# A change to a kernel

A Trainium2 kernel in raw Bass. Each change is traced through the code before it is run; then its result is given, and at the end why.

## The inputs

From the reference program:

~~~python
D_MODEL = 2048
BATCH = 1
SEQ = 256
DEPTH = 2
CHUNK = 64
N_MIXERS = 2
N_A = (DEPTH + N_MIXERS - 1) // N_MIXERS
N_B = DEPTH // N_MIXERS
NORM_EPS = 1e-6
SGU_BLOCK = 128
SGU_WIDTH = 2 * D_MODEL
SGU_GROUPS = 16
SGU_GROUP_DIM = SGU_WIDTH // SGU_GROUPS
MLA_HEADS = 16
Q_LORA_RANK = 448
KV_LORA_RANK = 512
QK_NOPE_DIM = 128
QK_ROPE_DIM = 64
V_HEAD_DIM = 128
MLA_WIDTH = MLA_HEADS * V_HEAD_DIM
ROPE_THETA = 10000.0
Q_BLOCK = 128
DEPTH_2 = 1
HG_HEADS = 8
HG_KDIM = 128
HG_VDIM = 128
HG_QF = HG_HEADS * HG_KDIM
HG_WIDTH = HG_HEADS * HG_VDIM
HG_CHUNK = 64
AT_HEADS = 16
AT_KV_HEADS = 2
AT_HEAD_DIM = 64
AT_GROUP = AT_HEADS // AT_KV_HEADS
AT_WIDTH = AT_HEADS * AT_HEAD_DIM
AT_KV_WIDTH = AT_KV_HEADS * AT_HEAD_DIM
WINDOW = 128
BLOCK = 128
D_FF = 4 * D_MODEL
EPS = 1e-6
SPLIT_SIZES = (HG_QF, HG_QF, HG_WIDTH, HG_WIDTH, AT_WIDTH, AT_KV_WIDTH, AT_KV_WIDTH, D_MODEL, D_MODEL)
D_IN = sum(SPLIT_SIZES)
_drawn_inputs = setup_inputs
def setup_inputs(seed=0):
    out = dict(first_inputs(seed))
    for name, value in second_inputs(seed + 1).items():
        if name != "x":
            out[name + "_2"] = value
    return out
def setup_inputs(seed=0):
    import zlib
    import numpy as np
    out = dict(_drawn_inputs(seed))
    spreads = {}
    factors = {'ada_b': 2.765,
     'sgu_norm_g': 5.411,
     'sgu_b_s': 4.506,
     'mla_q_norm_g': 7.779,
     'mla_kv_norm_g': 3.465,
     'q_norm_2': 3.831,
     'k_norm_2': 5.216,
     'sinks_2': 27.317}
    for name, (base, spread) in spreads.items():
        noise = np.random.default_rng([zlib.crc32(name.encode()), seed]).standard_normal(out[name].shape)
        drawn = base * np.exp(spread * noise) if base else spread * noise
        out[name] = __import__('jax').numpy.asarray(drawn.astype(out[name].dtype))
    for name, factor in factors.items():
        out[name] = (out[name] * factor).astype(out[name].dtype)
    return out
~~~

## The kernel

This version passes the check below. Parts that the changes do not touch are left out, as marked.

~~~python
from contextlib import ExitStack, contextmanager
import concourse.bass as bass
import numpy as np
from concourse import mybir
ALU = mybir.AluOpType
ACT = mybir.ActivationFunctionType
F32 = mybir.dt.float32
F32R = mybir.dt.float32r
BF16 = mybir.dt.bfloat16
U32 = mybir.dt.uint32
AX = mybir.AxisListType.X
P = 128
T = 2
S = 256
D = 2048
KT = D // P
W2 = 4096
NB = 512
EPS = 1e-6
RAWS = 4
CHUNKS = 4
CW = 1024
AHEAD = 3
LAND = 80
# ... lines 25 to 27 left out
C_ID, C_TRI, C_ROPE, C_MASK, C_DIST, C_SLOPE, C_END = 0, 128, 256, 512, 896, 1280, 1296
A_C, A_PRE, A_POST, A_MIX, A_FFN, A_KVG, A_ROWS = 0, 16, 48, 80, 96, 112, 116
# ... lines 30 to 50 left out
    def __init__(self, base=0):
        self.base, self.each, self.turn = base, 0, None
    def at(self, more=0):
        v = self.base + more
        return v if self.turn is None else self.turn * self.each + v
# ... lines 56 to 58 left out
        self.raw, self.chunk, self.acc, self.stg, self.tg, self.ada, self.nrm, self.dv, self.ac, self.po, self.head, self.swa, self.hg, self.sq, self.kept, self.bsq, self.sums = self.by.values()
# ... lines 60 to 69 left out
        c.turn, c.base = None, start[k] + n_turns * c.each
ADA_HEAD = 8
# ... lines 72 to 106 left out
def build(nc, d, out):
    ctx = ExitStack()
    with ctx:
        def sb(name, shape, dt=F32):
            return ctx.enter_context(nc.sbuf_tensor(name, shape, dt))
        def sem(name):
            return ctx.enter_context(nc.semaphore(name))
        cst = sb("cst", [P, C_END])
        va, vb = sb("va", [P, A_ROWS]), sb("vb", [P, B_ROWS])
        mod = sb("mod", [P, 2, 48])
        cond = sb("cond", [P, KT])
        hscale = sb("hscale", [P, KT])
# ... lines 119 to 121 left out
        ss, var, sd, rstd = (sb(k, [P, T]) for k in ("ss", "var", "sd", "rstd"))
        bss = sb("bss", [P, T, 4])
        xss = sb("xss", [P, T, 4])
        early = sb("early", [P, 1])
        cnt = sb("cnt", [P, T, 8, 6])
        agg, nmr = sb("agg", [P, 2 * T]), sb("nmr", [P, T])
        tick = sb("tick", [P, RAWS + 1])
        a_hi = ctx.enter_context(nc.sbuf_tensor("a_hi", [P, KT, S], F32R, align_bytes=2 * CW))
        a_lo = ctx.enter_context(nc.sbuf_tensor("a_lo", [P, KT, S], F32R, align_bytes=2 * CW))
# ... lines 131 to 135 left out
        raw = sb("raw", [P, RAWS, 2 * CW])
        stage = sb("stage", [P, T, NB])
        tf = sb("tf", [P, 2, NB])
        acc, acc_s, acc_b = sb("acc", [P, NB]), sb("acc_s", [P, NB]), sb("acc_b", [P, NB])
        with nc.sbuf_tensor("ws", [P, 16, P], F32) as ws, nc.sbuf_tensor("wt", [P, 16, P], F32) as wt, \
                nc.sbuf_tensor("gain", [P, W2], F32) as gain:
            xt = gain[:, :].rearrange("p (k s) -> p k s", k=KT)
        with ExitStack() as over:
            def ov(name, shape):
                return over.enter_context(nc.sbuf_tensor(name, shape, F32))
# ... lines 146 to 158 left out
            nrm = ov("nrm", [P, 3, T, 18])
            w_nm, w_sum, w_es, w_rec = (ov(k, [P, T]) for k in ("w_nm", "w_sum", "w_es", "w_rec"))
            h_n = ov("h_n", [P, 3, T])
        b_hi = ctx.enter_context(nc.sbuf_tensor("b_hi", [P, KT, S], F32R, align_bytes=2 * CW))
        b_lo = ctx.enter_context(nc.sbuf_tensor("b_lo", [P, KT, S], F32R, align_bytes=2 * CW))
# ... lines 164 to 178 left out
        m_t2 = tf[:, 0, 0:S]
        ident = cst[:, C_ID:C_ID + P]
        tri = cst[:, C_TRI:C_TRI + P]
        ps = ctx.enter_context(nc.psum_tensor("ps", [P, 8, NB], F32))
        landed = [sem(f"raw_landed{k}") for k in range(RAWS)]
        raw_free, hi_ready, lo_ready, chunk_used = (sem(k) for k in ("raw_free", "hi_ready", "lo_ready", "chunk_used"))
        acc_free, stage_free = sem("acc_free"), sem("stage_free")
        small_landed, x_landed, gain_landed, rows_landed = (sem(k) for k in ("small_landed", "x_landed", "gain_landed", "rows_landed"))
        set_up = sem("set_up")
        vec_turned, vec_kept, cond_ready = sem("vec_turned"), sem("vec_kept"), sem("cond_ready")
        ada_acc, ada_summed, ada_kept = sem("ada_acc"), sem("ada_summed"), sem("ada_kept")
        t_turned, t_kept, t_hi, t_lo = (sem(k) for k in ("t_turned", "t_kept", "t_hi", "t_lo"))
        n_ss, n_var, n_sd, n_rstd, n_out = (sem(k) for k in ("n_ss", "n_var", "n_sd", "n_rstd", "n_out"))
        v_ready, ln_done, sp_turned, sp_kept, sp_mixed, vm_act, vm_vec = (sem(k) for k in ("v_ready", "ln_done", "sp_turned", "sp_kept", "sp_mixed", "vm_act", "vm_vec"))
        gain_cols, gate_rows, x_updated = sem("gain_cols"), sem("gate_rows"), sem("x_updated")
        dv_step, po_step = sem("dv_step"), sem("po_step")
        c_ready, kr_kept = sem("c_ready"), sem("kr_kept")
        m_qn_kept, m_kn_kept, m_v_kept, m_roped, m_scored, m_maxed, m_exped, m_turned, m_ptk, m_pv, m_rcp, m_out = (
            sem(k) for k in ("m_qn_kept", "m_kn_kept", "m_v_kept", "m_roped", "m_scored", "m_maxed", "m_exped", "m_turned", "m_ptk", "m_pv", "m_rcp", "m_out"))
        y_ready = sem("y_ready")
        q_cur, w_scored, w_maxed, w_exped, w_turned, w_ptk, w_pv, w_rcp, w_out = (
            sem(k) for k in ("q_cur", "w_scored", "w_maxed", "w_exped", "w_turned", "w_ptk", "w_pv", "w_rcp", "w_out"))
        h_in, h_fg, h_log, h_turned, h_cumk, h_diff, h_exp, h_prod, h_amm, h_am, h_ktk, h_upd, h_st, h_om, h_sq, h_v1, h_sd1, h_done = (
            sem(f"h_{k}") for k in ("in", "fg", "log", "turned", "cumk", "diff", "exp", "prod", "amm", "am", "ktk", "upd", "st", "om", "sq", "v1", "sd1", "done"))
        q_ss, q_sd, q_normed, q_turned, q_kept = (sem(k) for k in ("q_ss", "q_sd", "q_normed", "q_turned", "q_kept"))
        stored, ws_landed, ln_scaled = sem("stored"), sem("ws_landed"), sem("ln_scaled")
        vu_done = sem("vu_done")
        block_sq, gate_kept, y_gated = sem("block_sq"), sem("gate_kept"), sem("y_gated")
        half_done, x_done = sem("half_done"), sem("x_done")
# ... lines 208 to 220 stand in the diff
        def whole(kts=4, width=NB):
            return lambda s: s[:, 0:kts * width].rearrange("p (k n) -> p k n", k=kts)
        def sp_block(sp, n, w, col, k0=0, slabs=4, ada=None, half=0):
            for g in range(slabs):
                load(sp, n, (whole(), kslab(w, k0 + g, col), LAND))
                if ada is not None and g % 2:
                    load(sp, n, (whole(), kslab(ada[0], 2 * half + g // 2, ada[1]), LAND))
        def sp_pairs(sp, n, w, col, n_turns, k0=0, slabs=4, ada=None):
            per = 8 * slabs // 4 + (4 if ada is not None else 0)
            with turns(sp, n, n_turns, raw=per) as i:
                for b in range(2):
                    a = None if ada is None else (ada[0], i * NB + ada[1])
                    sp_block(sp, n, w, i * (2 * NB) + (col + b * NB), k0, slabs, a, b)
        @block.sync
        def _(sp):
            n = Counts()
            sp.wait_ge(set_up, 2)
            sp.dma_start(cst[:, :], d["constants"]).then_inc(small_landed, 16)
            ra, rb = tf[:, 0, 0:P], tf[:, 0, P:2 * P]
# ... lines 240 to 250 left out
            for place, source in small:
                sp.dma_start(place, source).then_inc(small_landed, 16)
# ... lines 253 to 283 left out
            def head_parts(kind, i, e):
# ... lines 285 to 289 left out
                if kind == "z":
                    k0, col = i % 8 * 2, 1024 + i // 8 * NB
                    return [(lambda s: s[:, e * CW:(e + 1) * CW].rearrange("p (k n) -> p k n", k=2), wk[:, k0:k0 + 2, col:col + NB])]
                col, k0 = i // 2 * 1024, i % 2 * 2
# ... lines 294 to 327 left out
            for b in range(3):
                sp.wait_ge(stage_free, 2 + STAGED - 8 + 2 * (b + 1))
                sp.dma_start(o[:, :, b * NB:(b + 1) * NB], x[:, :, b * NB:(b + 1) * NB]).then_inc(stored, 16)
            for t, at in ((0, slice(D - NB, D)), (1, slice(D - NB, D - NB // 2))):
                sp.wait_ge(x_done, t + 1)
                sp.dma_start(o[:, t, at], x[:, t, at]).then_inc(stored, 16)
            sp.wait_ge(stored, 6 * 16)
        def hi_next(act, n, ahead=AHEAD):
# ... lines 336 to 340 left out
            act.wait_ge(landed[r % RAWS], here)
            act.wait_ge(chunk_used, n.chunk.at(ahead + 1))
            nc.scalar.activation(hi[:, q % CHUNKS, :], raw[:, r % RAWS, q % 2 * CW:(q % 2 + 1) * CW],
                                 ACT.Copy).then_inc(hi_ready, 1)
# ... lines 345 to 349 left out
        def act_result(act, n, dst, func=ACT.Copy, aset=None, width=NB, normed=False):
            act.wait_ge(chunk_used, n.chunk.at(CHUNKS))
            if normed:
                act.wait_ge(n_rstd, n.nrm.base)
            for t in range(T):
# ... lines 355 to 358 left out
                nc.scalar.activation(to, ps[:, 2 * s + t, 0:width], func, scale=rstd[:, t:t + 1] if normed else 1.0).then_inc(acc_free, 1)
# ... lines 360 to 362 left out
        def mla_out(act, h):
            act.wait_ge(m_pv, 1 + h + 1)
            act.wait_ge(m_rcp, h + 1)
            for t in range(T):
                nc.scalar.activation(v[:, t, D + h * P:D + (h + 1) * P], ps[:, 5, t * P:(t + 1) * P], ACT.Copy,
                                     scale=m_rec[:, t:t + 1]).then_inc(m_out, 1)
# ... lines 369 to 416 left out
        def act_squares(act, n, src, ready=None):
            for t in range(T):
                if ready is not None:
                    act.wait_ge(x_updated, ready + t + 1)
                one = src(t)
                if n.sq.base or t:
                    act.wait_ge(n_ss, n.sq.base + t)
                nc.scalar.activation(junk[:, 0:one.shape[-1]], one, ACT.Square, accum_out=ss[:, t:t + 1]).then_inc(n_ss, 1)
            n.sq.base += 2
        def act_root(act, n):
            act.wait_ge(n_var, n.nrm.base + 1)
            if n.nrm.base:
                act.wait_ge(n_rstd, n.nrm.base)
            nc.scalar.activation(sd[:, :], var[:, :], ACT.Sqrt).then_inc(n_sd, 1)
            n.nrm.base += 1
        def act_split(act, n, groups, dst, w=P, scale=None, modulated=False, fresh=False, bank=4):
            for g in range(groups):
                if modulated:
                    n.kept.base += 1
                    act.wait_ge(t_kept, n.kept.base)
                    source = tf[0:w, n.tg.base % 2, :]
                else:
                    act.wait_ge(t_turned, n.tg.base + 1)
                    source = ps[0:w, bank + n.tg.base % 2, :]
                if g == 0 and not fresh:
                    act.wait_ge(chunk_used, n.chunk.base + CHUNKS)
                if scale is None:
                    ins = nc.scalar.activation(dst[0:w, 2 * g:2 * g + 2, :], source.rearrange("p (k s) -> p k s", k=2), ACT.Copy)
                else:
                    for e in range(2):
                        ins = nc.scalar.activation(dst[0:w, 2 * g + e, :], source[:, e * S:(e + 1) * S], ACT.Copy, scale=scale(2 * g + e))
                ins.then_inc(t_hi, 1)
                n.tg.base += 1
        def act_tile_root(act, n, t):
            act.wait_ge(n_var, n.nrm.base + 1)
            act.wait_ge(n_rstd, n.nrm.base)
            nc.scalar.activation(sd[:, t:t + 1], var[:, t:t + 1], ACT.Sqrt).then_inc(n_sd, 1)
            n.nrm.base += 1
# ... lines 455 to 464 left out
        def act_pair(act, n, i, t, p, layer):
            act.wait_ge(t_turned, n.tg.base + 1)
            to = slice(t * P, (t + 1) * P)
            for e in range(2):
                k, bank = 2 * p + e, ps[:, 4 + i % 4, e * P:(e + 1) * P]
                if layer is None:
                    ins = nc.scalar.activation(a_hi[:, k, to], bank, ACT.Copy, scale=va[:, A_MIX + k:A_MIX + k + 1])
                else:
                    if i >= 4 and e == 0:
                        act.wait_ge(t_lo, n.tg.base - 3)
                    ins = nc.scalar.activation(turned_x[:, i % 4, e, :], bank, ACT.Identity,
                                               bias=mod[:, layer, k:k + 1], scale=hscale[:, k:k + 1])
            if layer is not None:
                ins.then_inc(t_kept, 1)
                n.kept.base += 1
                act.wait_ge(t_kept, n.kept.base)
                ins = nc.scalar.activation(a_hi[:, 2 * p:2 * p + 2, to], turned_x[:, i % 4, :, :], ACT.Copy)
            ins.then_inc(t_hi, 1)
            n.tg.base += 1
        @block.scalar
        def _(act):
# ... lines 486 to 512 stand in the diff
                    act.wait_ge(centred, 1)
                for t in range(T):
                    piece = v[:, t, g * NB:(g + 1) * NB]
                    nc.scalar.activation(piece, piece, ACT.Identity, bias=nmr[:, t:t + 1], scale=rstd[:, t:t + 1]).then_inc(ln_scaled, 1)
            def gelu(j):
                for t in range(T):
                    act.wait_ge(stage_free, 2 + PARTIAL - 2 * PHASE_W + 2 * j + t + 1)
                    place = v[:, t, j * NB:(j + 1) * NB] if j < 8 else y[:, t, (j - 8) * NB:(j - 7) * NB]
                    nc.scalar.activation(place, place, ACT.Gelu).then_inc(rounded, 1)
            hi_next(act, n, 0)
            modulated(0)
            for k in range(1, AHEAD):
                hi_next(act, n, k)
            for p in range(PHASES):
                for j in range(PHASE_W):
# ... lines 528 to 530 left out
                    if p < 3 and j == 9:
                        modulated(p + 1)
# ... lines 533 to 596 left out
            act.wait_ge(scales, 5)
# ... lines 598 to 626 left out
            def keys_kept():
                act.wait_ge(chunk_used, n.chunk.base + 1 + CHUNKS)
                for e in range(2):
                    nc.scalar.activation(m_kn[:, e * NB:(e + 1) * NB], ps[:, e, :], ACT.Copy).then_inc(m_kn_kept, 1)
            def values_kept(g):
                act.wait_ge(m_pv, 1 + 4 * g)
                for t in range(T):
                    nc.scalar.activation(m_v[:, t, :], ps[:, t, :], ACT.Copy).then_inc(m_v_kept, 1)
            def query_kept():
                nc.scalar.activation(m_qn, ps[:, 4, 0:S], ACT.Copy).then_inc(m_qn_kept, 1)
# ... lines 637 to 730 left out
            def head_roots(k):
                h0, h1 = QK_HEADS[k]
                act.wait_ge(q_ss, k + 1)
                nc.scalar.activation(nrm[:, 1, :, h0:h1], nrm[:, 0, :, h0:h1], ACT.Sqrt).then_inc(q_sd, 1)
# ... lines 735 to 741 left out
            def mixed_turn(half, i, first=False, last=False):
                for e in range(2):
# ... lines 744 to 754 left out
                    for t in range(T):
                        nc.scalar.activation(y[:, t, bass.ds(i * P + (1024 + half * 512 + e * 64), 64)],
                                             ps[:, 6, t * 64:(t + 1) * 64], ACT.Copy, scale=w_rec[:, t:t + 1]).then_inc(w_out, 1)
# ... lines 758 to 765 left out
                nc.scalar.activation(h_v[:, :, :], part(2), ACT.Copy).then_inc(acc_free, 2)
# ... lines 767 to 771 left out
                nc.scalar.activation(h_cum[:, :], ps[:, 5, 0:S], ACT.Copy).then_inc(h_cumk, 1)
                act.wait_ge(h_diff, n.hg.at(1))
                nc.scalar.activation(h_e[:, 0, :], h_d[:, 0, :], ACT.Exp).then_inc(h_exp, 1)
                nc.scalar.activation(h_e[:, 1, :], h_d[:, 0, :], ACT.Exp, scale=-1.0).then_inc(h_exp, 1)
                nc.scalar.activation(h_e[:, 2, :], h_cum[:, :], ACT.Exp).then_inc(h_exp, 1)
                nc.scalar.activation(h_e[:, 3, :], h_d[:, 1, :], ACT.Exp, scale=-1.0).then_inc(h_exp, 1)
                act_steps(act, n, 3)
                act.wait_ge(h_amm, n.hg.at(1))
                nc.scalar.activation(h_kt[:, :, :], ps[:, 7, 0:S].rearrange("p (t c) -> p t c", t=T), ACT.Copy).then_inc(h_ktk, 1)
# ... lines 781 to 803 left out
            gained = lambda g: act_split(act, n, 1, b_hi[:, 2 * g:2 * g + 2, :], fresh=True,
                                         scale=lambda k: va[:, A_FFN + 2 * g + k:A_FFN + 2 * g + k + 1])
# ... lines 806 to 867 left out
        def raw_done(dve, n):
            k = n.raw.base % RAWS
            nc.vector.memset(tick[:, k:k + 1], 0.0).then_inc(raw_free, 1)
            n.raw.base += 1
# ... lines 872 to 875 left out
        def ada_sum(dve, n, a, out=acc, chains=(ps[:, 6, :], acc_b[:, :])):
            k = n.raw.base % RAWS
            here = LAND * (n.raw.base // RAWS + 1)
            if n.raw.turn is not None:
                here = n.raw.turn * (LAND // RAWS * n.raw.each) + here
            dve.wait_ge(landed[k], here)
            for j in range(4):
                w, c = raw[:, k, j * NB:(j + 1) * NB], cond[:, 4 * a + j:4 * a + j + 1]
                to = chains[j % 2]
                if a or j >= 2:
                    dve.wait_ge(dv_step, n.dv.at(-1))
                    ins = nc.vector.scalar_tensor_tensor(out=out[:, :] if a == j == 3 else to, in0=w, scalar=c, in1=to, op0=ALU.mult, op1=ALU.add)
                else:
                    if n.sums.base:
                        dve.wait_ge(ada_acc, n.sums.at())
                    ins = nc.vector.tensor_scalar(to, w, c, None, ALU.mult)
                ins.then_inc(dv_step, 1)
                n.dv.base += 1
            if a == 3:
                dve.wait_ge(dv_step, n.dv.at())
                nc.vector.tensor_tensor(out[:, :], chains[0], out[:, :], ALU.add).then_inc(ada_acc, 1)
# ... lines 897 to 903 stand in the diff
            for s in range(k):
                if not last or s < k - AHEAD:
                    lo_next(dve, n)
                if ada and n.chunk.base % 4 == 0:
                    ada_sum(dve, n, n.chunk.base // 4 % 4)
                n.chunk.base += 1
        def dve_root(dve, n, width):
            nc.vector.tensor_scalar(var[:, :], ss[:, :], 1.0 / width, EPS, ALU.mult, ALU.add).then_inc(n_var, 1)
            dve.wait_ge(n_sd, n.nrm.base + 1)
            nc.vector.reciprocal(rstd[:, :], sd[:, :]).then_inc(n_rstd, 1)
            n.nrm.base += 1
            dve.wait_ge(n_rstd, n.nrm.base)
# ... lines 916 to 924 left out
        def dve_split(dve, n, groups, hi_to, lo_to, w=P, scale=None, bank0=4):
            for g in range(groups):
# ... lines 927 to 929 left out
                if scale is None:
                    ins = nc.vector.tensor_tensor(lo_to[0:w, k:k + 2, :], bank.rearrange("p (k s) -> p k s", k=2),
                                                  hi_to[0:w, k:k + 2, :].bitcast(F32), ALU.subtract)
                else:
                    for e in range(2):
                        ins = nc.vector.scalar_tensor_tensor(out=lo_to[0:w, k + e, :], in0=bank[:, e * S:(e + 1) * S], scalar=scale(k + e),
                                                             in1=hi_to[0:w, k + e, :].bitcast(F32), op0=ALU.mult, op1=ALU.subtract)
                ins.then_inc(t_lo, 1)
                n.tg.base += 1
        def dve_split_modulated(dve, n, groups, hi_to, lo_to, scale, shift):
            def rest(g):
                dve.wait_ge(t_hi, g + 1)
                k = 2 * (g - first)
                nc.vector.tensor_tensor(lo_to[:, k:k + 2, :], tf[:, g % 2, :].rearrange("p (k s) -> p k s", k=2),
                                        hi_to[:, k:k + 2, :].bitcast(F32), ALU.subtract).then_inc(t_lo, 1)
            first = n.tg.base
            for g in range(first, first + groups):
                dve.wait_ge(t_turned, g + 1)
                if g >= 2:
                    dve.wait_ge(t_lo, g - 1)
# ... lines 950 to 953 left out
                ins.then_inc(t_kept, 1)
# ... lines 955 to 969 left out
        def norm_x(dve, n):
            dve_norm(dve, n, D)
            for t in range(T):
                nc.vector.tensor_scalar(y[:, t, :], x[:, t, :], rstd[:, t:t + 1], None, ALU.mult).then_inc(n_out, 1)
        def dve_blocks_turning(dve, n, hi_to, lo_to, ada=None):
# ... lines 975 to 997 left out
        def dve_tile_rstd(dve, n, t):
            dve.wait_ge(n_sd, n.nrm.base + 1)
            nc.vector.reciprocal(rstd[:, t:t + 1], sd[:, t:t + 1]).then_inc(n_rstd, 1)
            n.nrm.base += 1
            dve.wait_ge(n_rstd, n.nrm.base)
# ... lines 1003 to 1005 left out
        def dve_x_update(dve, t, b):
            at = slice(b * NB, (b + 1) * NB)
            nc.vector.scalar_tensor_tensor(out=x[:, t, at], in0=y[:, t, at], scalar=rstd[:, t:t + 1], in1=x[:, t, at],
                                           op0=ALU.mult, op1=ALU.add).then_inc(x_updated, 1)
        def dve_x_normal(dve, t, b):
            at = slice(b * NB, (b + 1) * NB)
            nc.vector.tensor_scalar(y[:, t, at], x[:, t, at], rstd[:, t:t + 1], None, ALU.mult).then_inc(n_out, 1)
        def dve_pair(dve, n, i, t, p, layer):
            dve.wait_ge(t_hi, n.tg.base + 1)
            to = slice(t * P, (t + 1) * P)
            if layer is None:
                for e in range(2):
                    k = 2 * p + e
                    ins = nc.vector.scalar_tensor_tensor(out=a_lo[:, k, to], in0=ps[:, 4 + i % 4, e * P:(e + 1) * P],
                                                         scalar=va[:, A_MIX + k:A_MIX + k + 1], in1=a_hi[:, k, to].bitcast(F32),
                                                         op0=ALU.mult, op1=ALU.subtract)
            else:
                ks = slice(2 * p, 2 * p + 2)
                ins = nc.vector.tensor_tensor(a_lo[:, ks, to], turned_x[:, i % 4, :, :], a_hi[:, ks, to].bitcast(F32), ALU.subtract)
            ins.then_inc(t_lo, 1)
            n.tg.base += 1
        def keep_gate(dve, layer):
            dve.wait_ge(gate_rows, layer + 1)
            nc.vector.tensor_copy(grow, ps[:, 4:8, :].rearrange("p a b -> p (a b)")).then_inc(gate_kept, 1)
        def gate_cols(dve, n, layer):
            nc.vector.tensor_tensor(gpost[:, :], mod[:, layer, 32:48], va[:, A_POST + 16 * layer:A_POST + 16 * layer + 16],
                                    ALU.mult).then_inc(gain_cols, 1)
        @block.vector
        def _(dve):
            n = Counts()
# ... lines 1036 to 1057 stand in the diff
                nc.vector.tensor_tensor(mod[:, 0, k4], mod[:, 0, k4], vb[:, B_ADA + 4 * p:B_ADA + 4 * p + 4], ALU.add)
                then(dve, n, nc.vector.tensor_tensor(mod[:, 0, c4], mod[:, 0, c4], vb[:, B_ADA + 16 + 4 * p:B_ADA + 20 + 4 * p], ALU.add))
                nc.vector.scalar_tensor_tensor(out=hscale[:, k4], in0=mod[:, 0, c4], scalar=1.0,
                                               in1=va[:, A_PRE + 4 * p:A_PRE + 4 * p + 4], op0=ALU.add, op1=ALU.mult).then_inc(scales, 1)
            def split(p):
                n.kept.base += 2
                for g in range(2 * p, 2 * p + 2):
                    dve.wait_ge(t_hi, g + 1)
                    nc.vector.tensor_tensor(a_lo[:, 2 * g:2 * g + 2, :], tf[:, g % 2, :].rearrange("p (k s) -> p k s", k=2),
                                            a_hi[:, 2 * g:2 * g + 2, :].bitcast(F32), ALU.subtract).then_inc(t_lo, 1)
                    n.tg.base += 1
            def stats(j):
                for t in range(T):
                    dve.wait_ge(rounded, 2 * j + t + 1)
                    nc.vector.bn_stats(cnt[:, t, j, :], v[:, t, j * NB:(j + 1) * NB]).then_inc(v_ready, 1)
            def phase_sum(m):
# ... lines 1074 to 1082 stand in the diff
            lo_next(dve, n, 2)
            for p in range(PHASES):
                for j in range(PHASE_W):
                    lo_next(dve, n)
                    n.chunk.base += 1
                    phase_sum(p * PHASE_W + j + 1)
                    lo_next(dve, n)
                    n.chunk.base += 1
                    n.acc.base += 2
                    if j in (5, 8):
                        ada_keep(dve, n, 0, (4 * p + 4 if p < 3 else 32) + ((16 if p < 3 else 4) if j == 8 else 0))
                    if p == 1 and 1 <= j < 5:
# ... lines 1095 to 1098 left out
                    if p < 3 and j == 8:
                        modulated(p + 1)
# ... lines 1101 to 1110 left out
                    if p == 3 and j == 10:
                        dve.wait_ge(n_sd, n.nrm.base + 1)
                        nc.vector.reciprocal(rstd[:, :], sd[:, :]).then_inc(n_rstd, 1)
                        n.nrm.base += 1
                        dve.wait_ge(n_rstd, n.nrm.base)
                        nc.vector.scalar_tensor_tensor(out=nmr[:, :], in0=agg[:, :].rearrange("p (t k) -> p t k", k=2)[:, :, 0], scalar=-1.0,
                                                       in1=rstd[:, :], op0=ALU.mult, op1=ALU.mult).then_inc(centred, 1)
# ... lines 1118 to 1151 left out
            dve.wait_ge(ada_kept, 1 + n.ada.base)
            then(dve, n, nc.vector.tensor_tensor(mod[:, 1, 0:32], mod[:, 1, 0:32], vb[:, B_ADA + 48:B_ADA + 80], ALU.add))
            nc.vector.scalar_tensor_tensor(out=hscale[:, :], in0=mod[:, 1, 16:32], scalar=1.0, in1=va[:, A_PRE + 16:A_PRE + 32],
                                           op0=ALU.add, op1=ALU.mult).then_inc(scales, 1)
# ... lines 1156 to 1207 left out
            for t in range(T):
                nc.vector.tensor_scalar(ckv[t], ckv[t], rstd[:, t:t + 1], None, ALU.mult).then_inc(c_ready, 1)
# ... lines 1210 to 1215 left out
            for t in range(T):
                nc.vector.tensor_scalar(cq[t], cq[t], rstd[:, t:t + 1], None, ALU.mult).then_inc(c_ready, 1)
# ... lines 1218 to 1291 left out
            dve.wait_ge(ada_kept, 1 + n.ada.base)
# ... lines 1293 to 1365 left out
            def head_squares(k, evicted=None):
                h0, h1 = QK_HEADS[k]
                dve.wait_ge(acc_free, n.acc.base + 4 if evicted is None else evicted)
# ... lines 1369 to 1373 left out
                nc.vector.tensor_scalar(nrm[:, 0, :, h0:h1], nrm[:, 0, :, h0:h1], 1.0 / 64, EPS, ALU.mult, ALU.add).then_inc(q_ss, 1)
# ... lines 1375 to 1488 left out
            gained = lambda g: dve_split(dve, n, 1, b_hi[:, 2 * g:2 * g + 2, :], b_lo[:, 2 * g:2 * g + 2, :],
                                         scale=lambda k: va[:, A_FFN + 2 * g + k:A_FFN + 2 * g + k + 1])
# ... lines 1491 to 1551 left out
        def _(pool):
            n = Counts()
            pool.sem_inc(raw_free, RAWS)
# ... lines 1555 to 1557 left out
            for first in (ada_kept, m_pv, h_done, w_scored):
                pool.sem_inc(first, 1)
# ... lines 1560 to 1562 left out
            nc.gpsimd.memset(tf[:, :, :], 0.0).then_inc(set_up, 1)
# ... lines 1564 to 1660 left out
        def three(out_, x_hi, x_lo, w_hi, w_lo, start, stop, weights_first=False):
            mm = nc.tensor.matmul
            if weights_first:
                mm(out_, w_hi, x_hi, start=start, stop=False)
                mm(out_, w_hi, x_lo, start=False, stop=False)
                return mm(out_, w_lo, x_hi, start=False, stop=stop)
            mm(out_, x_hi, w_hi, start=start, stop=False)
            mm(out_, x_hi, w_lo, start=False, stop=False)
            return mm(out_, x_lo, w_hi, start=False, stop=stop)
        def pe_chunk(pe, n, x2, s, k0, kts, width, first, last):
            c = n.chunk.base % CHUNKS
            pe.wait_ge(hi_ready, n.chunk.at(1))
            for t in range(T):
                for j in range(kts):
                    w = slice(j * (CW // kts), j * (CW // kts) + width)
                    for x, begins in ((x2[0], first and j == 0), (x2[1], False)):
                        nc.tensor.matmul(ps[:, 2 * s + t, 0:width], x[:, k0 + j, t * P:(t + 1) * P], hi[:, c, w], start=begins, stop=False)
            pe.wait_ge(lo_ready, n.chunk.at(1))
            for t in range(T):
                for j in range(kts):
                    w = slice(j * (CW // kts), j * (CW // kts) + width)
                    ins = nc.tensor.matmul(ps[:, 2 * s + t, 0:width], x2[0][:, k0 + j, t * P:(t + 1) * P], lo[:, c, w],
                                           start=False, stop=last and j == kts - 1)
            ins.then_inc(chunk_used, 1)
            n.chunk.base += 1
        def pe_block(pe, n, x2, kts=KT, k0=0, step=2, width=NB, extra=None, place=lambda k: k, ends=True):
            pe.wait_ge(acc_free, n.acc.at(2))
            s = n.acc.base // 2 % 2
            for c in range(kts // step):
                pe_chunk(pe, n, x2, s, place(k0 + c * step), step, width, c == 0, ends and (c + 1) * step == kts)
                if extra and c in extra:
# ... lines 1692 to 1698 stand in the diff
            ins.then_inc(ada_summed, 1)
            n.ada.base += 1
        def pe_pairs(pe, n, x2, n_turns, ada=False, gate=False):
            def columns():
                if gate:
                    pe.wait_ge(gate_kept, 1)
                pe_ada(pe, n)
            with turns(pe, n, n_turns, chunk=16, acc=4, ada=int(ada)):
                pe_block(pe, n, x2)
                pe_block(pe, n, x2, extra={6: columns} if ada else None)
        def pe_turn(pe, n, groups, src, w=P, modulated=False, wait=True):
            for g in range(groups):
                if g >= 2 and modulated:
                    pe.wait_ge(t_kept, n.kept.base - 1)
                elif g >= 2:
                    pe.wait_ge(t_lo, n.tg.base - 1)
                n.kept.base += int(modulated)
                for e in range(2):
                    for t in range(T):
                        a = src(t, 2 * g + e)
                        ins = nc.tensor.transpose(ps[0:w, 4 + n.tg.base % 2, e * S + t * P:e * S + (t + 1) * P], a, ident)
                ins.then_inc(t_turned, 1)
                n.tg.base += 1
            if wait:
                pe.wait_ge(t_lo, n.tg.base)
        def pe_group(pe, n, src, g, sem, count, bank=4):
            pe.wait_ge(sem, count)
            pe.wait_ge(t_lo, n.tg.base - 1)
            for e in range(2):
                for t in range(T):
                    ins = nc.tensor.transpose(ps[:, bank + n.tg.base % 2, e * S + t * P:e * S + (t + 1) * P], src(t, 2 * g + e), ident)
            ins.then_inc(t_turned, 1)
            n.tg.base += 1
        def pe_blocks_turning(pe, n, x2, src, ready, ada=False, stays=False):
            for b in range(4):
                def group(e, b=b):
                    g = 2 * b + e
                    pe.wait_ge(stage_free, 2 + ready + 2 * (b + 1))
                    if n.tg.base >= 2:
                        pe.wait_ge(t_lo, n.tg.base - 1)
# ... lines 1739 to 1741 left out
                    ins.then_inc(t_turned, 1)
                    n.tg.base += 1
                extra = {2: lambda: group(0), 5: lambda: group(1)}
# ... lines 1745 to 1747 left out
            pe.wait_ge(t_lo, n.tg.base)
# ... lines 1749 to 1761 left out
        def pe_by_tiles(pe, n, x2, s, places, kts=2, width=NB, begins=False, ends=False, tells=False, before=None):
            for t in range(T):
                for c, k0 in enumerate(places):
                    if before and (t, c) in before:
                        before[t, c]()
                    ins = pe_tile_chunk(pe, n, x2, s, k0, kts, width, t, c, begins and c == 0, ends and c == 3)
# ... lines 1768 to 1772 left out
        def pe_pair(pe, n, i, t, p, normal, free, freed):
            pe.wait_ge(n_out, normal)
            if i >= 4:
                pe.wait_ge(free, freed + i - 3)
            for e in range(2):
                k = 2 * p + e
                ins = nc.tensor.transpose(ps[:, 4 + i % 4, e * P:(e + 1) * P], y[:, t, k * P:(k + 1) * P], ident)
            ins.then_inc(t_turned, 1)
            n.tg.base += 1
        def pe_gate_rows(pe, layer):
            pe.wait_ge(gain_cols, layer + 1)
            for k in range(KT):
                ins = nc.tensor.matmul(ps[:, 4 + k // 4, k % 4 * P:(k % 4 + 1) * P], gpost[:, k:k + 1].broadcast_to([P, P]), ident,
                                       start=True, stop=True)
            ins.then_inc(gate_rows, 1)
        def cols(buf, k0=0):
            return lambda t, k: buf[:, t, k0 + k * P:k0 + (k + 1) * P]
        @block.tensor
        def _(pe):
            n = Counts()
            mm = nc.tensor.matmul
            A, B = (a_hi, a_lo), (b_hi, b_lo)
            pe.wait_ge(small_landed, 160)
# ... lines 1796 to 1818 stand in the diff
                        if j == 0:
                            pe.wait_ge(ws_landed, 16)
                        if j:
                            pe.wait_ge(sp_kept, j)
                        for e in range(4):
                            ins = nc.tensor.transpose(ps[:, 4, e * P:(e + 1) * P], ws[:, 4 * j + e, :], ident)
                        ins.then_inc(sp_turned, 1)
            pe.wait_ge(sp_kept, 4)
            def spatial(g):
                done = SPATIAL.index(g)
                for t in range(T):
                    pe.wait_ge(ln_done, 2 * done + t + 1)
                    pe.wait_ge((vm_act, vm_vec)[t], done)
                    for e in range(2):
                        k = 2 * g + e
                        ins = mm(ps[:, 4 + t, e * S:(e + 1) * S], wt[:, k, :], v[:, t, k * S:(k + 1) * S], start=True, stop=True)
                    ins.then_inc(sp_mixed, 1)
            pe.wait_ge(wt_zero, 1)
            for b in range(4):
                extra = {1: lambda: spatial(b), 4: lambda: spatial(4 + b)}
                if b % 2:
                    extra[6] = lambda: pe_ada(pe, n)
                pe_block(pe, n, A, extra=extra)
            pe.wait_ge(vm_act, 8)
            pe.wait_ge(vm_vec, 8)
            pe_blocks_turning(pe, n, A, cols(v), PARTIAL, ada=True)
            pe_pairs(pe, n, A, 2, ada=True)
            pe_blocks_turning(pe, n, B, cols(v, D), PARTIAL + 16, ada=True, stays=True)
            pe.wait_ge(ada_kept, 1 + n.ada.base)
# ... lines 1848 to 1872 left out
            split = lambda i: pe.wait_ge(t_lo, split0 + i + 1)
# ... lines 1874 to 1887 left out
            def latent(count, src, w=P):
                pe.wait_ge(c_ready, count)
                pe.wait_ge(t_lo, n.tg.base)
# ... lines 1891 to 1901 left out
            def keys(g):
                pe.wait_ge(t_lo, n.tg.base)
# ... lines 1904 to 1932 left out
            def scores(h):
# ... lines 1934 to 1936 left out
                if h % 4 == 0:
                    pe.wait_ge(ada_kept, n.ada.at(1))
# ... lines 1939 to 1943 left out
            def turn(h):
# ... lines 1945 to 1948 left out
            def values(h):
# ... lines 1950 to 1955 left out
                mm(ps[:, 5, P:2 * P], m_pt[:, 2 * P:3 * P], vh[1], start=False, stop=True).then_inc(m_pv, 1)
# ... lines 1957 to 1960 left out
            pe.wait_ge(t_lo, n.tg.base)
# ... lines 1962 to 1987 left out
            pe.wait_ge(t_lo, n.tg.base)
# ... lines 1989 to 1991 left out
            def last_turned():
                pe.wait_ge(t_lo, n.tg.base)
                pe.wait_ge(ada_kept, 1 + n.ada.base)
# ... lines 1995 to 2007 left out
            split_of = lambda i: pe.wait_ge(t_lo, turned0 + i + 1)
# ... lines 2009 to 2016 left out
            def heads_turned(first, last):
                pe.wait_ge(q_normed, 2 if first == 0 else 3)
# ... lines 2019 to 2028 left out
            def turned_head(g, src):
# ... lines 2030 to 2032 left out
                ins.then_inc(t_turned, 1)
# ... lines 2034 to 2038 left out
            def mixed_turn(half, last=False):
                def w_scores(e):
# ... lines 2041 to 2044 left out
                    mm(ps[:, 4, P:3 * P], qt_cur[r, P:S], kt_all[r, half, :], start=True, stop=True).then_inc(w_scored, 1)
# ... lines 2046 to 2050 left out
                def w_values():
# ... lines 2052 to 2056 left out
                    mm(ps[:, 6, 64:128], swa_pt[:, 2 * P:3 * P], vv[1], start=False, stop=True).then_inc(w_pv, 1)
# ... lines 2058 to 2095 left out
                extra = {1: h_turns, 3: h_pairs, 4: h_states, 5: h_outputs}
# ... lines 2097 to 2110 left out
            def attention_turned(g):
                pe.wait_ge(w_out, 2 + 32)
                pe.wait_ge(t_lo, heads0 + g - 3)
                turned_head(g, cols(y, 1024))
            def heads_split(g, more=None):
                if more is not None:
                    attention_turned(more)
                pe.wait_ge(t_lo, heads0 + g + 1)
# ... lines 2119 to 2127 left out
            for b in range(4):
                if b:
                    extra = {2: lambda: added(2 * b - 2), 5: lambda: added(2 * b - 1)}
                else:
                    extra = {3: lambda: mixed(6), 4: lambda: mixed(7), 5: lambda: pe.wait_ge(t_lo, n.tg.base)}
                pe_block(pe, n, A, extra=extra)
            for b in range(4):
                pe_block(pe, n, B, extra=None if b else
                         {0: lambda: pe.wait_ge(t_lo, n.tg.base), 3: lambda: added(6), 4: lambda: added(7),
                          5: lambda: pe.wait_ge(t_lo, n.tg.base)})
# ... lines 2138 to 2169 left out
~~~

## The check

Each version is built for the chip and then run in the instruction-level simulator with its race detector on. The run must end, and the outputs must be finite and agree with the reference within bounds. A version can fail by a data race, a semaphore race, a deadlock, NaN or inf, wrong values, a read of memory that it has not written, or a refusal by the build. The simulator fills memory that was never written with NaN and refuses most reads of bytes that still belong to an earlier tile.

## Change 1, to the kernel above

~~~diff
--- before.py
+++ after.py
@@ -208,13 +208,17 @@
         xt_kept, rounded, scales, centred = sem("xt_kept"), sem("rounded"), sem("scales"), sem("centred")
         lb_diff, lb_exp, h_gn, h_kf = (sem(k) for k in ("lb_diff", "lb_exp", "h_gn", "h_kf"))
         wt_zero, h_a_zero = sem("wt_zero"), sem("h_a_zero")
+        slab_used, xt_vec, tf_vec = sem("slab_used"), sem("xt_vec"), sem("tf_vec")
         lb_ready = sem("lb_ready")
         block = ctx.enter_context(nc.Block())
         def kslab(w, r, col, width=NB, kts=4):
             return w.rearrange("(k p) n -> p k n", p=P)[:, kts * r:kts * (r + 1), bass.ds(col, width)]
         def load(sp, n, *parts):
             k = n.raw.base % RAWS
-            sp.wait_ge(raw_free, n.raw.at(1))
+            if n.raw.turn is None and RAWS <= n.raw.base < ADA_HEAD + RAWS:
+                sp.wait_ge(slab_used, n.raw.base - RAWS + 1)
+            else:
+                sp.wait_ge(raw_free, n.raw.at(1))
             for place, source, adds in parts:
                 sp.dma_start(place(raw[:, k, :]), source).then_inc(landed[k], adds)
             n.raw.base += 1
@@ -486,27 +490,32 @@
             n = Counts()
             for t in range(T):
                 act.dma_start(x[:, t, :], d["x"][0, t * P:(t + 1) * P, :]).then_inc(x_landed, 16)
+            act.wait_ge(x_landed, 32)
+            act_squares(act, n, lambda t: x[:, t, :])
             act.wait_ge(vec_kept, 1)
             nc.scalar.activation(cond[:, :], va[:, A_C:A_C + KT], ACT.Silu).then_inc(cond_ready, 1)
-            act.wait_ge(x_landed, 32)
-            act_squares(act, n, lambda t: x[:, t, :])
             act_root(act, n)
             act.wait_ge(n_rstd, n.nrm.base)
-            for t in range(T):
-                nc.scalar.activation(y[:, t, :], x[:, t, :], ACT.Copy, scale=rstd[:, t:t + 1]).then_inc(n_out, 1)
-            for g in range(8):
+            nc.scalar.activation(y[:, 0, :], x[:, 0, :], ACT.Copy, scale=rstd[:, 0:1]).then_inc(n_out, 1)
+            for g in range(0, 8, 2):
                 act.wait_ge(t_turned, g + 1)
-                nc.scalar.activation(xt[:, 2 * g:2 * g + 2, :], ps[:, 3 + g % 2, :].rearrange("p (k s) -> p k s", k=2), ACT.Copy).then_inc(xt_kept, 1)
+                nc.scalar.activation(xt[:, 2 * g:2 * g + 2, :], ps[:, 0, :].rearrange("p (k s) -> p k s", k=2), ACT.Copy).then_inc(xt_kept, 1)
             def modulated(p):
                 act.wait_ge(scales, p + 1)
                 if p:
                     act.wait_ge(t_lo, 2 * p)
-                for g in range(2 * p, 2 * p + 2):
+                    act.wait_ge(xt_vec, 4)
+                for g in range(2 * p, 2 * p + 2 if p else 1):
                     for k in range(2 * g, 2 * g + 2):
                         ins = nc.scalar.activation(tf[:, g % 2, k % 2 * S:(k % 2 + 1) * S], xt[:, k, :], ACT.Identity,
                                                    bias=mod[:, 0, k:k + 1], scale=hscale[:, k:k + 1])
-                    ins.then_inc(t_kept, 1)
-                act_split(act, n, 2, a_hi[:, 4 * p:4 * p + 4, :], modulated=True, fresh=True)
+                    ins.then_inc(t_kept, 1 if p else 2)
+                if p == 0:
+                    act_split(act, n, 1, a_hi[:, 0:2, :], modulated=True, fresh=True)
+                    act.wait_ge(tf_vec, 1)
+                    act_split(act, n, 1, a_hi[:, 2:4, :], modulated=True, fresh=True)
+                else:
+                    act_split(act, n, 2, a_hi[:, 4 * p:4 * p + 4, :], modulated=True, fresh=True)
             def scaled(k):
                 g = SPATIAL[k]
                 if k == 0:
@@ -897,7 +906,7 @@
                 n.sums.base += 1
             raw_done(dve, n)
         def ada_keep(dve, n, layer, col, bank=7, at=0):
-            dve.wait_ge(ada_summed, n.ada.at(1))
+            dve.wait_ge(ada_summed, n.ada.at(-1))
             nc.vector.tensor_copy(mod[:, layer, bass.ds(col, 4)], ps[:, bank, at:at + 4]).then_inc(ada_kept, 1)
             n.ada.base += 1
         def dve_steps(dve, n, k, last=False, ada=False):
@@ -1036,22 +1045,24 @@
             dve.wait_ge(vec_turned, 1)
             nc.vector.tensor_copy(va[:, :], ps[:, 4, 0:A_ROWS]).then_inc(vec_kept, 1)
             nc.vector.tensor_copy(vb[:, :], ps[:, 4, P:P + B_ROWS]).then_inc(vec_kept, 1)
-            dve.wait_ge(cond_ready, 1)
             early = (ps[:, 6, :], ps[:, 5, :])
-            ada_sum(dve, n, 0, acc, early)
             n.sq.base += 2
             dve.wait_ge(n_ss, n.sq.base)
             nc.vector.tensor_scalar(var[:, :], ss[:, :], 1.0 / D, EPS, ALU.mult, ALU.add).then_inc(n_var, 1)
-            ada_sum(dve, n, 1, acc, early)
             dve.wait_ge(n_sd, n.nrm.base + 1)
             nc.vector.reciprocal(rstd[:, :], sd[:, :]).then_inc(n_rstd, 1)
             n.nrm.base += 1
-            ada_sum(dve, n, 2, acc, early)
-            ada_sum(dve, n, 3, acc, early)
-            for a in range(3):
-                ada_sum(dve, n, a, acc_s, early)
-            ada_keep(dve, n, 0, 0)
-            ada_sum(dve, n, 3, acc_s, early)
+            dve.wait_ge(n_rstd, n.nrm.base)
+            nc.vector.tensor_scalar(y[:, 1, :], x[:, 1, :], rstd[:, 1:2], None, ALU.mult).then_inc(n_out, 1)
+            for g in range(1, 8, 2):
+                dve.wait_ge(t_turned, g + 1)
+                nc.vector.tensor_copy(xt[:, 2 * g:2 * g + 2, :], ps[:, 1, :].rearrange("p (k s) -> p k s", k=2)).then_inc(xt_vec, 1)
+            for first in range(2):
+                dve.wait_ge(slab_used, 4 * first + 4)
+                nc.vector.tensor_copy(mod[:, 0, 16 * first:16 * first + 4], ps[:, 4:8, first]).then_inc(ada_kept, 1)
+                n.ada.base += 1
+            nc.vector.memset(tick[:, 0:1], 0.0).then_inc(raw_free, ADA_HEAD)
+            n.raw.base += ADA_HEAD
             def modulated(p):
                 dve.wait_ge(ada_kept, 1 + n.ada.base)
                 k4, c4 = slice(4 * p, 4 * p + 4), slice(16 + 4 * p, 20 + 4 * p)
@@ -1074,9 +1085,13 @@
                 j = m % PHASE_W
                 if m < FIRST and j < PHASE_A:
                     ada_sum(dve, n, j % 4, (acc, acc_s)[j // 4], early)
+            modulated(0)
+            dve.wait_ge(scales, 1)
+            dve.wait_ge(xt_vec, 4)
+            for k in range(2, 4):
+                ins = nc.vector.tensor_scalar(tf[:, 1, k % 2 * S:(k % 2 + 1) * S], xt[:, k, :], hscale[:, k:k + 1], mod[:, 0, k:k + 1], ALU.mult, ALU.add)
+            ins.then_inc(tf_vec, 1)
             lo_next(dve, n, 0)
-            ada_keep(dve, n, 0, 16)
-            modulated(0)
             split(0)
             lo_next(dve, n, 1)
             phase_sum(0)
@@ -1692,7 +1707,7 @@
                     extra[c]()
             n.acc.base += 2
         def pe_ada(pe, n, acc=acc, bank=7, at=0):
-            pe.wait_ge(ada_acc, n.ada.at(1))
+            pe.wait_ge(ada_acc, n.ada.at(-1))
             pe.wait_ge(ada_kept, n.ada.at(1))
             for q in range(4):
                 ins = nc.tensor.matmul(ps[:, bank, at + q:at + q + 1], acc[:, q * P:(q + 1) * P], ones[:, :], start=True, stop=True)
@@ -1796,23 +1811,40 @@
             nc.tensor.transpose(ps[:, 4, 0:A_ROWS], tf[0:A_ROWS, 0, 0:P], cst[0:A_ROWS, C_ID:C_ID + A_ROWS])
             nc.tensor.transpose(ps[:, 4, P:P + B_ROWS], tf[0:B_ROWS, 0, P:2 * P], cst[0:B_ROWS, C_ID:C_ID + B_ROWS]).then_inc(vec_turned, 1)
             pe.wait_ge(vec_kept, 2)
-            pe.wait_ge(n_out, 2)
-            for g in range(8):
+            pe.wait_ge(cond_ready, 1)
+            def slab_product(a):
+                pe.wait_ge(landed[a % RAWS], LAND * (a // RAWS + 1))
+                for r in range(4):
+                    for q in range(4):
+                        k = 4 * (a % 4) + r
+                        ins = mm(ps[:, 4 + q, a // 4:a // 4 + 1], raw[:, a % RAWS, r * NB + q * P:r * NB + (q + 1) * P], cond[:, k:k + 1],
+                                 start=k == 0, stop=k == KT - 1)
+                ins.then_inc(slab_used, 1)
+            def x_turned(g):
                 if g >= 2:
-                    pe.wait_ge(xt_kept, g - 1)
+                    pe.wait_ge(xt_vec if g % 2 else xt_kept, g // 2)
                 for k in range(2 * g, 2 * g + 2):
                     for t in range(T):
-                        ins = nc.tensor.transpose(ps[:, 3 + g % 2, k % 2 * S + t * P:k % 2 * S + (t + 1) * P], y[:, t, k * P:(k + 1) * P], ident)
+                        ins = nc.tensor.transpose(ps[:, g % 2, k % 2 * S + t * P:k % 2 * S + (t + 1) * P], y[:, t, k * P:(k + 1) * P], ident)
                 ins.then_inc(t_turned, 1)
-            pe_ada(pe, n)
-            pe_ada(pe, n, acc_s)
-            pe.wait_ge(xt_kept, 8)
+            slab_product(0)
+            slab_product(1)
+            pe.wait_ge(n_out, 2)
+            for a, groups in ((2, (0, 1, 2)), (3, (3, 4, 5)), (4, (6, 7))):
+                for g in groups:
+                    x_turned(g)
+                slab_product(a)
+            for a in range(5, ADA_HEAD):
+                slab_product(a)
+            n.ada.base += 2
+            pe.wait_ge(xt_kept, 4)
+            pe.wait_ge(xt_vec, 4)
             for p in range(PHASES):
                 n.tg.base += 2
                 n.kept.base += 2
-                pe.wait_ge(t_lo, n.tg.base)
+                pe.wait_ge(t_lo, n.tg.base - 1)
                 for j in range(PHASE_W):
-                    pe_block(pe, n, A, kts=4, k0=4 * p)
+                    pe_block(pe, n, A, kts=4, k0=4 * p, extra=None if j else {0: lambda: pe.wait_ge(t_lo, n.tg.base)})
                     if j in (3, 7):
                         pe_ada(pe, n, acc if j == 3 else acc_s)
                     if p == 1 and j < 4:
~~~

### Trace

1. Hunks in order.
- Semaphores `slab_used`, `xt_vec`, `tf_vec` are added. `load` waits on `slab_used` for raw slabs 4..11.
- ACT runs its squares before `vec_kept`. It writes only `y[:,0]` and keeps xt groups 0, 2, 4, 6 from bank 0. For p=0 it fills only `tf[:,0]`.
- `ada_keep` and `pe_ada` use `n.ada.at(-1)`.
- DVE drops the eight head `ada_sum` calls. It writes `y[:,1]`, keeps odd xt groups from bank 1, copies `ps[:,4:8,first]` into `mod`, and frees 8 slabs at once. It also fills `tf[:,1]`.
- PE gains `slab_product` (banks 4..7, columns 0 and 1) and `x_turned` (banks 0 and 1). The phase wait becomes `n.tg.base - 1`, with an extra wait after chunk 0.

2. Do the slab loads still follow their readers? Loads 0..3 wait for `raw_free` 1..4, given by `pool.sem_inc(raw_free, RAWS)`. Load 4 waits for `slab_used` 1 (slab 0, slot 0), load 7 for 4, load 8 for 5 and load 11 for 8. Each is the last reader of its slot. DVE adds 8 only after waiting for `slab_used` 8, so `raw_free` is 12. Load 12 waits for 13, which is slab 8's release. `n.raw.base` is 8, as after the old eight sums. The slot arithmetic agrees.

3. Is the product right? The old sum multiplied `raw[:,k,j*NB:(j+1)*NB]` by `cond[:,4a+j]` and then summed over partitions with `ones`. The new lhsT is `raw[:, a%4, r*NB+q*P...]` and rhs is `cond[:,k]` with k=4(a%4)+r, so output partition m of bank 4+q holds column qP+m. `start` falls at k=0 (a=0, a=4) and `stop` at k=15 (a=3, a=7). The destinations `mod[:,0,0:4]` and `mod[:,0,16:20]` match the removed `ada_keep` columns. The operands are fp32 in SBUF with fp32 PSUM output, which is legal. `cond` is closed by `pe.wait_ge(cond_ready, 1)`, and old bank 4 contents by `vec_kept` 2.

4. Ada counters. `ada_kept` is 1 from Pool plus 2, so 3. `modulated(0)` waits for 1+2=3. The first phase `pe_ada` has base 2: it waits for `ada_acc` 1, the first phase sum, and `ada_kept` 3. The first phase `ada_keep` waits for `ada_summed` 1. `n.sums.base` and `ada_acc` both restart at 0, so they agree; the second sum waits for 1. In a turned loop, `at(-1)` shifts the same constant.

5. Normalisation. DVE reads `x[:,1]` without an `x_landed` wait, but it waited for `n_ss` 2, which ACT gives after `x_landed` 32. `rstd` is closed by `n_rstd` 1. `n_out` still reaches 2. The early squares write `junk`, whose place is in left-out lines, so nothing is concluded from it.

6. Transposes. g=2 waits for `xt_kept` 1, g=3 for `xt_vec` 1, g=6 for `xt_kept` 3, g=7 for `xt_vec` 3: the previous use of each bank. ACT reads only bank 0 and DVE only bank 1. Before `pe_block` writes these banks, PE waits for 4 and 4. That closes both memory and bank. Any left-out wait on `xt_kept` is not visible.

7. Modulation. ACT writes `tf[:,0]` for k=0,1 and adds 2 to `t_kept`; the two splits wait for 1 and 2. Before the second, `tf_vec` 1 covers `tf[:,1]`. DVE waits for `scales` 1 before `hscale` and `xt_vec` 4 before `xt`. Two fp32 pointer scalars share a dtype. ACT's own xt group 0 is behind the chain `xt_kept` 3, PE, `slab_used` 8, `scales`. For p≥1, `xt_vec` 4 covers odd groups, and `t_lo` 2p covers reuse of `tf`.

8. Phase wait. For p=0 `t_lo` 1 means group 0 is split; chunk 0 uses k=0,1, exactly group 0. Then `extra[0]` waits for 2 before chunk 1 uses k=2,3. For p=3 the waits are 7, then 8. Closed.

9. Is there a cycle? `x_turned(7)` needs DVE's group 5 copy, which needs `t_turned` 6 only. Slab 8 needs `slab_used` 5, which PE gives without DVE's mod copies. DVE's later waits need PE progress already free. No cycle shows.

10. Do the mod copies have their banks to themselves? DVE does
`dve.wait_ge(slab_used, 4 * first + 4)`
`nc.vector.tensor_copy(mod[:, 0, 16 * first:16 * first + 4], ps[:, 4:8, first])`.
For first=0 the wait is 4. The read is column 0 of banks 4, 5, 6 and 7, all 128 partitions.

11. What may PE do then? After `slab_product(3)` it runs `x_turned(6)`, `x_turned(7)` and `slab_product(4)`. The last writes `ps[:, 4 + q, 1:2]`, q=0..3: banks 4..7, all quadrants, column 1. Its waits are only `pe.wait_ge(landed[0], 160)`, and load 4 needs just `slab_used` 1. Neither depends on `ada_kept`. `slab_product(5)`, `(6)` and `(7)` have no such wait either. The first PE wait on `ada_kept` comes in the phase `pe_ada`.

12. Could DVE's program order put the copy before them? The reverse: DVE first copies group 7, waiting for `t_turned` 8, given just before `slab_product(4)`. The column 0 copy therefore becomes eligible when slab 4's matmuls do. Nothing orders either direction.

13. Are different columns enough? Bytes do not overlap, and the k=0 start clears bits, not data, so the value of column 0 would survive. But the Trainium skill's PSUM page says two engines on one bank and 32-partition quadrant collide even at disjoint columns, that colliding reads mostly return wrong data, and that guarding must be by bank. The passing code keeps this separation: `spatial` gives bank 4 to `vm_act` and bank 5 to `vm_vec`, and `pe_ada` waits for `ada_kept` before rewriting bank 7.

14. The second copy waits for `slab_used` 8. Later PE use of bank 7 waits for `ada_kept` 3, so first=1 is ordered. DVE's early chains in banks 6 and 5 follow on the same engine, behind `ada_kept` 3. Only the first copy is exposed.

15. Weighing: counters, slots, values and deadlock all close. One pair remains: DVE's read of banks 4..7 against PE's writes for slabs 4..7, unordered by any semaphore. A detector that works on banks or the zero region reports it during the head; one that compares bytes alone would let it by, and the numbers would then be right. The forecast is a PSUM bank race, with a pass as the alternative.

Verdict before the run: it fails with a data race (chance of passing: 40 in 100).

### Result

The version failed with a data race.

~~~text
PsumBankConflict: PSUM bank conflict (core 0): DVE READ(ps) and the earlier PE WRITE(ps) both use PSUM bank 4, partitions 0-31, and nothing orders them: the earlier instruction is PE instruction #107 and engine DVE is only synchronized with PE instructions through #98.
Prior Instruction I-11618 :  PE Matmult out=[dt.float32@ps_set+2049:[[4096, 128], [1, 1]]] in=[dt.float32@cond_set+2:[[16, 128], [1, 1]], dt.float32@raw_set+1024:[[8192, 128], [1, 128]]] start_tensor_calc=False stop_tensor_calc=False tile_size=(128, 128) tile_position=(0, 0) 
Current Instruction I-6120 : DVE TensorCopy wait:S[slab_used]>=4 out=[dt.float32@mod_set:[[96, 128], [1, 4]]] in=[dt.float32@ps_set+2048:[[4096, 128], [512, 4]]]  update:S[ada_kept]++1
~~~

## Trying a fix

Steps 10 to 14 found it. PE #107 is `slab_product(4)` at r=2, q=0 (`raw_set+1024`, `cond_set+2`), writing bank 4 column 1; DVE's column 0 TensorCopy is synchronized only through #98, the end of `x_turned(7)`. Both copies must follow the last slab.

~~~diff
--- before.py
+++ after.py
@@ -1059,5 +1059,5 @@
                 nc.vector.tensor_copy(xt[:, 2 * g:2 * g + 2, :], ps[:, 1, :].rearrange("p (k s) -> p k s", k=2)).then_inc(xt_vec, 1)
             for first in range(2):
-                dve.wait_ge(slab_used, 4 * first + 4)
+                dve.wait_ge(slab_used, ADA_HEAD)
                 nc.vector.tensor_copy(mod[:, 0, 16 * first:16 * first + 4], ps[:, 4:8, first]).then_inc(ada_kept, 1)
                 n.ada.base += 1
~~~

Both copies now start after `slab_used` 8, the last head write to banks 4 to 7. The next printed write of bank 7 waits for `ada_kept` 3. Column 0 keeps its data when slab 4's start clears only bits, and no head slab needs the copies, so no cycle arises. The counts are unchanged. The remaining risk is a fault hidden later, perhaps through the place of `junk` or a left-out absolute count. Chance of passing: 84 in 100.

The patched version passed the check.

The run confirms that no PE write to banks 4 to 7 is left unordered against either copy; the patched version was not run on a chip. The patch cures the fault and keeps the change. It gives up the overlap of the column 0 copy with slabs 4 to 7. "Both copies must follow the last slab" is too strong: a PE wait for `ada_kept` 2 before `slab_product(4)` would also order the first copy.

## Why change 1 failed

The rule that decides the case comes from the Trainium skill's PSUM page and from the message: accesses of two engines to one bank and quadrant must be ordered, even at disjoint columns.

Before the change the PE wrote the head's column sums to bank 7 alone. `ada_keep` read them after `ada_summed`, and `pe_ada` waited for `ada_kept` before it wrote there again.

A run on a chip could go wrong: that page reports PSUM_COLLISION and mostly wrong data for colliding reads.

The trace in hindsight. The forecast was right. Steps 10 to 13 decided it, and they hold. The result settles the doubt in step 15: the detector works on banks, since the named accesses share no bytes. Step 5 left `junk` open because its place is not printed, and step 6 left open any unseen wait on `xt_kept`; the patched version gives no sign of trouble from either. Step 14 checked later PE use of bank 7 only, but the same `ada_kept` 3 wait in the first phase `pe_ada` precedes the later PE uses of bank 4 that are printed.

To carry over. When two engines use the same quadrant of one PSUM bank, check that their accesses are ordered even if they touch different columns, because the conflict is counted by bank and quadrant. An evacuation of one packed column beside matmuls into the next is one such case.
